# Second MLP product: token sums rewritten as 64-row half-contraction matmuls, paired on different PSUM banks and ordered by a hand-made semaphore

A Trainium2 kernel in Tile, reviewed for correctness before it was run.

## The reference

~~~python
import jax, jax.numpy as jnp
from jax import lax
import numpy as np
D_MODEL = 1024
BATCH = 1
SEQ = 1024
DEPTH = 1
GRID_W = 64
CTX_LEN = 256
MIX_WIDTH = D_MODEL
POOL_WIDTH = MIX_WIDTH // 2
N_POOL_GROUPS = 4
POOL_GROUP_DIM = POOL_WIDTH // N_POOL_GROUPS
POOL_WINDOWS = (2, 4, 8, 16)
ATTN_WIDTH = MIX_WIDTH - POOL_WIDTH
N_HEADS = 8
HEAD_DIM = ATTN_WIDTH // N_HEADS
NA_KH = 8
NA_KW = 16
NA_QB = 16
NA_KB = 32
NA_NCB = GRID_W // NA_QB
D_FF = 4 * D_MODEL
N_MOD = 6
EPS = 1e-6
kernel_name = 'hybrid_pool_natten_dit_block'
def _rmsnorm(x, g):
    x32 = x.astype(jnp.float32)
    y = x32 * lax.rsqrt(jnp.mean(x32 * x32, axis=-1, keepdims=True) + EPS)
    return (y * g.astype(jnp.float32)).astype(x.dtype)
def _modulate(x, gain, shift, scale):
    return _rmsnorm(x, gain) * (1 + scale) + shift
def _project(h, w_in_l):
    p = h @ w_in_l
    B, L, _ = p.shape
    u = p[..., :POOL_WIDTH]
    q, k, v = jnp.split(p[..., POOL_WIDTH:], 3, axis=-1)
    shp = (B, L, N_HEADS, HEAD_DIM)
    return u, q.reshape(shp), k.reshape(shp), v.reshape(shp)
def _pool_mixer(u, pool_w, pool_scale):
    B, L, _ = u.shape
    u32 = u.reshape(B, L, N_POOL_GROUPS, POOL_GROUP_DIM).astype(jnp.float32)
    cs = jnp.concatenate([jnp.zeros_like(u32[:, :1]), jnp.cumsum(u32, axis=1)], axis=1)
    t = jnp.arange(L)
    diffs = []
    for g, w in enumerate(POOL_WINDOWS):
        lo = w // 2
        hi = w - 1 - lo
        start = jnp.clip(t - lo, 0, L)
        end = jnp.clip(t + hi + 1, 0, L)
        count = (end - start).astype(jnp.float32)[None, :, None]
        diffs.append((cs[:, end, g] - cs[:, start, g]) / count - u32[:, :, g])
    d = jnp.stack(diffs, axis=2).astype(u.dtype)
    y = jnp.einsum('blgc,gcd->blgd', d, pool_w)
    return y.reshape(B, L, POOL_WIDTH) * pool_scale
def _na_column_tables():
    qcol = np.arange(GRID_W).reshape(NA_NCB, NA_QB)
    q_start = np.clip(qcol - NA_KW // 2, 0, GRID_W - NA_KW)
    kc0 = np.clip(np.arange(NA_NCB) * NA_QB - NA_KW // 2, 0, GRID_W - NA_KB)
    col_idx = kc0[:, None] + np.arange(NA_KB)
    kc = col_idx[:, None, :]
    mask = (kc >= q_start[:, :, None]) & (kc < q_start[:, :, None] + NA_KW)
    dc = np.clip(kc - qcol[:, :, None] + NA_KW - 1, 0, 2 * NA_KW - 2)
    return col_idx.astype(np.int32), mask, dc.astype(np.int32)
def _neighbourhood_attention(q, k, v, k_ctx, v_ctx, rpb):
    B, L, H, Dh = q.shape
    rows = L // GRID_W
    kh = min(NA_KH, rows)
    col_np, mask_np, dc_np = _na_column_tables()
    col_idx = jnp.asarray(col_np)
    col_mask = jnp.asarray(mask_np)[:, :, None, :]
    dc_idx = jnp.asarray(dc_np)[:, :, None, :]
    qg = q.reshape(B, rows, GRID_W, H, Dh)
    kg = k.reshape(B, rows, GRID_W, H, Dh)
    vg = v.reshape(B, rows, GRID_W, H, Dh)
    scale = Dh ** -0.5
    n_loc = kh * NA_KB
    def row_block(r):
        rs = jnp.clip(r - kh // 2, 0, rows - kh)
        q_r = lax.dynamic_index_in_dim(qg, r, axis=1, keepdims=False).reshape(B, NA_NCB, NA_QB, H, Dh)
        k_b = lax.dynamic_slice_in_dim(kg, rs, kh, axis=1)[:, :, col_idx]
        v_b = lax.dynamic_slice_in_dim(vg, rs, kh, axis=1)[:, :, col_idx]
        s_loc = jnp.einsum('bnqhd,brnkhd->bhnqrk', q_r, k_b).astype(jnp.float32) * scale
        dr_idx = rs + jnp.arange(kh) - r + (NA_KH - 1)
        bias = rpb[:, dr_idx[None, None, :, None], dc_idx]
        s_loc = jnp.where(col_mask, s_loc + bias.astype(jnp.float32), -jnp.inf)
        s_ctx = jnp.einsum('bnqhd,bkhd->bhnqk', q_r, k_ctx).astype(jnp.float32) * scale
        s = jnp.concatenate([s_loc.reshape(B, H, NA_NCB, NA_QB, n_loc), s_ctx], axis=-1)
        p = jax.nn.softmax(s, axis=-1).astype(v.dtype)
        p_loc = p[..., :n_loc].reshape(B, H, NA_NCB, NA_QB, kh, NA_KB)
        p_ctx = p[..., n_loc:]
        o = (jnp.einsum('bhnqrk,brnkhd->bnqhd', p_loc, v_b)
             + jnp.einsum('bhnqk,bkhd->bnqhd', p_ctx, v_ctx))
        return o.reshape(B, GRID_W, H, Dh)
    out = lax.map(row_block, jnp.arange(rows))
    return jnp.moveaxis(out, 0, 1).reshape(B, L, H * Dh)
def _context_attention(q, k, v):
    B, C, H, Dh = q.shape
    s = jnp.einsum('bqhd,bkhd->bhqk', q, k).astype(jnp.float32) * (Dh ** -0.5)
    p = jax.nn.softmax(s, axis=-1).astype(v.dtype)
    return jnp.einsum('bhqk,bkhd->bqhd', p, v).reshape(B, C, H * Dh)
def _sq_relu_mlp(h, w1, w2):
    return jnp.square(jax.nn.relu(h @ w1)) @ w2
def setup_inputs(seed: int = 0) -> dict:
    key = jax.random.key(seed)
    ks = jax.random.split(key, 17)
    D = D_MODEL
    nrm = jax.random.normal
    return {
        'x': nrm(ks[0], (BATCH, SEQ, D), jnp.float32),
        'c': nrm(ks[1], (BATCH, D), jnp.float32),
        'ctx': nrm(ks[2], (BATCH, CTX_LEN, D), jnp.float32),
        'c_ctx': nrm(ks[3], (D,), jnp.float32),
        'w_mod': nrm(ks[4], (DEPTH, D, N_MOD * D), jnp.float32) * (0.5 * D ** -0.5),
        'b_mod': nrm(ks[5], (DEPTH, N_MOD * D), jnp.float32) * 0.02,
        'g_pre_mix': 1.0 + 0.1 * nrm(ks[6], (DEPTH, D), jnp.float32),
        'g_post_mix': 1.0 + 0.1 * nrm(ks[7], (DEPTH, D), jnp.float32),
        'g_pre_mlp': 1.0 + 0.1 * nrm(ks[8], (DEPTH, D), jnp.float32),
        'g_post_mlp': 1.0 + 0.1 * nrm(ks[9], (DEPTH, D), jnp.float32),
        'w_in': nrm(ks[10], (DEPTH, D, POOL_WIDTH + 3 * ATTN_WIDTH), jnp.float32) * D ** -0.5,
        'pool_w': nrm(ks[11], (DEPTH, N_POOL_GROUPS, POOL_GROUP_DIM, POOL_GROUP_DIM), jnp.float32) * POOL_GROUP_DIM ** -0.5,
        'pool_scale': 1.0 + 0.1 * nrm(ks[12], (DEPTH, POOL_WIDTH), jnp.float32),
        'rpb': 0.1 * nrm(ks[13], (DEPTH, N_HEADS, 2 * NA_KH - 1, 2 * NA_KW - 1), jnp.float32),
        'w_out': nrm(ks[14], (DEPTH, MIX_WIDTH, D), jnp.float32) * MIX_WIDTH ** -0.5,
        'w_mlp_in': nrm(ks[15], (DEPTH, D, D_FF), jnp.float32) * D ** -0.5,
        'w_mlp_out': nrm(ks[16], (DEPTH, D_FF, D), jnp.float32) * D_FF ** -0.5,
    }
def reference(x, c, ctx, c_ctx, w_mod, b_mod, g_pre_mix, g_post_mix, g_pre_mlp, g_post_mlp,
              w_in, pool_w, pool_scale, rpb, w_out, w_mlp_in, w_mlp_out):
    for l in range(DEPTH):
        last = l == DEPTH - 1
        mod_x = (jax.nn.silu(c) @ w_mod[l] + b_mod[l])[:, None, :]
        mod_c = jax.nn.silu(c_ctx) @ w_mod[l] + b_mod[l]
        sh1, sc1, gt1, sh2, sc2, gt2 = jnp.split(mod_x, N_MOD, axis=-1)
        csh1, csc1, cgt1, csh2, csc2, cgt2 = jnp.split(mod_c, N_MOD, axis=-1)
        h_x = _modulate(x, g_pre_mix[l], sh1, sc1)
        h_c = _modulate(ctx, g_pre_mix[l], csh1, csc1)
        u_x, q_x, k_x, v_x = _project(h_x, w_in[l])
        u_c, q_c, k_c, v_c = _project(h_c, w_in[l])
        attn_x = _neighbourhood_attention(q_x, k_x, v_x, k_c, v_c, rpb[l])
        mix_x = jnp.concatenate([_pool_mixer(u_x, pool_w[l], pool_scale[l]), attn_x], axis=-1) @ w_out[l]
        x = x + gt1 * _rmsnorm(mix_x, g_post_mix[l])
        y_x = _sq_relu_mlp(_modulate(x, g_pre_mlp[l], sh2, sc2), w_mlp_in[l], w_mlp_out[l])
        x = x + gt2 * _rmsnorm(y_x, g_post_mlp[l])
        if not last:
            attn_c = _context_attention(q_c, k_c, v_c)
            mix_c = jnp.concatenate([_pool_mixer(u_c, pool_w[l], pool_scale[l]), attn_c], axis=-1) @ w_out[l]
            ctx = ctx + cgt1 * _rmsnorm(mix_c, g_post_mix[l])
            y_c = _sq_relu_mlp(_modulate(ctx, g_pre_mlp[l], csh2, csc2), w_mlp_in[l], w_mlp_out[l])
            ctx = ctx + cgt2 * _rmsnorm(y_c, g_post_mlp[l])
    return x
_drawn_inputs = setup_inputs
def setup_inputs(seed=0):
    import zlib
    import numpy as np
    out = dict(_drawn_inputs(seed))
    spreads = {}
    factors = {'rpb': 8.0}
    for name, (base, spread) in spreads.items():
        noise = np.random.default_rng([zlib.crc32(name.encode()), seed]).standard_normal(out[name].shape)
        drawn = base * np.exp(spread * noise) if base else spread * noise
        out[name] = __import__('jax').numpy.asarray(drawn.astype(out[name].dtype))
    for name, factor in factors.items():
        out[name] = (out[name] * factor).astype(out[name].dtype)
    return out
~~~

## The kernel before

This version passed the check below.

Parts that the change does not touch are left out, as marked.

~~~python
from contextlib import ExitStack, contextmanager
from itertools import chain, islice
import numpy as np
import concourse.bass as bass
import concourse.tile as tile
from concourse import mybir
from concourse.masks import make_identity
from concourse._compat import with_exitstack
F32 = mybir.dt.float32
F32R = mybir.dt.float32r
AF = mybir.ActivationFunctionType
ALU = mybir.AluOpType
PSUM = bass.MemoryType.PSUM
DRAM = bass.MemoryType.DRAM
P = 128
D = 1024
KT = D // P
SEQ = 1024
NT = SEQ // P
CTX = 256
GW = 64
NH = 8
HD = 64
KH, KW = 8, 16
ROWS = SEQ // GW
DFF = 4096
EPS = 1e-6
WINDOWS = (2, 4, 8, 16)
BIG = 3.0e38
QR, QC = 16, 8
NM = GW // QC
NLOC = 3 * P
NKEY = NLOC + CTX
TR, TC = 31, 31
ULEN = QR * TC - 7
# ... lines 36 to 64 left out
def hybrid_block(ctx, tc, x, ctx_in, w_mod, b_mod, gp1, gp2, w_in, pool_w, rpb, w_out, w1, w2, vectors,
# ... lines 66 to 68 left out
    const = ctx.enter_context(tc.tile_pool(name="const", bufs=1))
    wraw = ctx.enter_context(tc.tile_pool(name="wraw", bufs=4))
    whl = ctx.enter_context(tc.tile_pool(name="whl", bufs=8))
    act = ctx.enter_context(tc.tile_pool(name="act", bufs=33))
    small = ctx.enter_context(tc.tile_pool(name="small", bufs=1))
    dram = ctx.enter_context(tc.tile_pool(name="dram", bufs=1, space=DRAM))
    def cst(name, shape, dt=F32):
        return const.tile(shape, dt, tag=name, name=name)
    def sm(name, n, bufs=1):
        return small.tile([P, n], F32, tag=name.split("_")[0], name=name, bufs=bufs)
    def page(name, dt=F32):
        return act.tile([P, 1024], dt, tag="pg", name=name)
    @contextmanager
    def in_order(*engines):
# ... lines 83 to 87 left out
        for i in block.bb.instructions[n:]:
            if i.engine in engines:
                if i.engine in last:
                    tc.add_manual_dep(i, last[i.engine].name,
# ... lines 92 to 102 left out
    def mean_square(junk, src, ms):
        nc.scalar.activation(junk, src, AF.Square, scale=D ** -0.5, accum_out=ms)
    def rsqrt_of(name, ms, more=None):
        v = sm(f"v{name}", 1, 4)
        if more is None:
# ... lines 108 to 138 left out
    def load(name, src):
        raw = wraw.tile([P, 1024], F32, tag="raw", name=f"{name}w")
        nc.sync.dma_start(raw.rearrange("p (a b) -> p a b", b=src.shape[-1]), src)
        return raw
    def high_low(name, raw, factor=1.0):
        hi = whl.tile([P, 1024], F32R, tag="hl", name=f"{name}h")
        lo = whl.tile([P, 1024], F32R, tag="hl", name=f"{name}l")
        split(raw, hi, lo, factor)
        return hi, lo
    def add_to(to, more):
        nc.gpsimd.dma_start(to, more, accum_op=add)
    def pair(w, kk, c0, n):
        return w[2 * kk * P : (2 * kk + 2) * P, c0 : c0 + n].rearrange("(a p) f -> p a f", p=P)
    def wk(w, k, lo, c, n):
        return w[k // 2][lo][:, (k % 2) * 512 + c : (k % 2) * 512 + c + n]
    def three(ps, ahi, alo, bhi, blo, first, last, more=False):
        nc.tensor.matmul(ps, ahi, bhi, start=first, stop=False, skip_group_check=more)
        nc.tensor.matmul(ps, ahi, blo, start=False, stop=False, skip_group_check=more)
        nc.tensor.matmul(ps, alo, bhi, start=False, stop=last, skip_group_check=more)
    def modulated(tmp, name, src, scale, shift, hi, lo, n, on_act=False, kept=None):
        h = tmp.tile([P, 512], F32, tag="t", name=f"{name}t", bufs=7)[:, :n] if kept is None else kept
# ... lines 160 to 194 left out
    def mod_out(name, acc):
        gates[name] = dram.tile([1, D], F32, tag=f"g{name}", name=f"g{name}")
# ... lines 197 to 203 left out
    ps_t = ctx.enter_context(tc.tile_pool(name="ps_t", bufs=2, space=PSUM))
    def lasting(name):
        return ps_t.tile([P, 512], F32, tag="T", name=name)
    sx = cst("sx", [P, KT])
    a2, s2 = cst("a2", [P, KT]), cst("s2", [P, KT])
    with tc.tile_pool(name="ps1", bufs=6, space=PSUM) as ps1, tc.tile_pool(name="tmp1", bufs=3) as tmp:
        def bank(name):
            if name[:2] == "pm" or name in ("pxt1_0", "pxt0_2", "pxt1_7", "pct2", "pct3"):
                return lasting(name)
            return ps1.tile([P, 512], F32, tag="mm", name=name)
        def once(name, shape):
            return tmp.tile(shape, F32, tag=name, name=name, bufs=1)
        ET = mybir.EngineType
# ... lines 217 to 312 left out
        def mod_kept(q, pm):
            mr = tmp.tile([P, 256], F32, tag="mrow", name=f"mrow{q}", bufs=2)
# ... lines 315 to 360 left out
        wu0h, wu0l = (whl.tile([P, 1024], F32R, tag="hl", name=f"wu0{n}") for n in "hl")
# ... lines 362 to 407 left out
        def stored_sum(name, place, a, b):
            stored[name] = dram.tile([P, 4, 512], F32, tag=f"tok{name}", name=f"tok{name}")
# ... lines 410 to 417 left out
        combined = {(n, of): dram.tile([P, 5, 256], F32, tag=f"w{of}{n}", name=f"w{of}{n}")[:, :4]
# ... lines 419 to 486 left out
        kept_row = dram.tile([P, D], F32, tag="row", name="row")
# ... lines 488 to 508 left out
        pwh, pwl = (tmp.tile([P, 512], F32R, tag=f"pw{n}", name=f"pw{n}", bufs=1) for n in "hl")
        dT = []
        def pooled(g, up):
# ... lines 512 to 521 left out
            ed = tmp.tile([P, 16], F32, tag="ed", name=f"ed{g}", bufs=2)
# ... lines 523 to 573 left out
        def pool_out(g):
            y = pools[g] = page(f"y{g}")
            for b in range(2):
                ps = bank(f"py{g}_{b}")
                hi, lo = dT[g][b]
                gs = slice(g * P, (g + 1) * P)
                three(ps, pwh[:, gs], pwl[:, gs], hi, lo, True, True)
                nc.scalar.activation(y[:, b * 512 : (b + 1) * 512], ps, AF.Identity, scale=npcol[:, g : g + 1])
        def pool_mixed(g):
            mp = mix["A11"][g] = wraw.tile([P, 1024], F32R, tag="raw", name=f"mix0_{g}")
# ... lines 584 to 594 left out
        pool_order.__enter__()
        with tc.issue_after(last[ET.DVE]), tc.issue_after(last[ET.Activation]):
            for i in range(2):
                ps = bank(f"pvc{i}")
# ... lines 599 to 609 left out
        def token_raw(name):
            raw = [tmp.tile([P, 512], F32, tag="t", name=f"{name}r{i}", bufs=7) for i in range(4)]
# ... lines 612 to 627 left out
        def pair_split(i):
            n, of = pairs[i]
            scale = 1.0 if of == "K" else -HD ** -0.5
            weights[n, of] = high_low(f"w{of}{n}", raws.pop(i), scale if n == "B11" else -scale)
        rows = [("sc", 4, k) for k in range(4, KT)] + [("a", 2, k) for k in range(KT)]
        def row_load(i):
            raws[rows[i]] = mod_part(*rows[i])
        def row_sum(i):
            name, _, k = rows[i]
            if name not in accs:
                accs[name] = mod_begin(name, 2, page)
            mod_add(accs[name], raws.pop(rows[i]), sx, k)
        plan = ("ww", "wr", "wr", "wr", "r", "wr", "r", "wr", "r", "w", "", "wr", "", "wr", "r", "w", "r", "w", "", "w", "", "w")
        turns = {"w": iter([(pair_load, pair_split, i) for i in range(len(pairs))]),
                 "r": iter([(row_load, row_sum, i) for i in range(len(rows))])}
        ring = [next(turns[c]) for c in "".join(plan)]
        assert next(turns["r"], None) is None and next(turns["w"], None) is None
        loads, uses = iter(ring), iter(ring)
        def fetch(n=1):
            for get, _, i in islice(loads, n):
                get(i)
        def use(step):
            for _, put, i in islice(uses, len(plan[step + 1]) if step + 1 < len(plan) else 0):
                put(i)
                fetch()
        def seventh(ps, j, a, w, begin):
            hi, lo = w
            for k in range(4):
                o = k * 256 + j * P
                three(ps, hi[:, o : o + P], lo[:, o : o + P], *rows_of[a][k], begin and k == 0, k == 3, more=not begin)
        vp = [page(f"v{i}") for i in range(4)]
        sraw = {}
        for n, m in enumerate((4, 5, 6, 7, 0, 1, 2, 3)):
            ps = bank(f"pv{m}")
            token_group(ps, wgt, lat_tok(m // 4, m % 4))
# ... lines 663 to 667 left out
            if n == 1:
                with tc.issue_after(last[ET.SP]):
                    sraw["S2"] = token_raw("S2")
            if 3 <= n < 7:
# ... lines 672 to 692 left out
        def tables(j):
# ... lines 694 to 697 left out
            u = wraw.tile([P, 1024], F32, tag="raw", name="U0w") if j == 0 else page(f"U{j}")
            u = u.rearrange("p (e t) -> p e t", e=2)
            for e in range(2):
                base = rpb.offset + (2 * j + e) * TR * TC
                nc.sync.dma_start(u[:, e, :ULEN], bass.AP(tensor=rpb.tensor, offset=base,
                                                                 ap=[[TC, QR], [1, QC], [1, ULEN]]))
            for e in range(2):
# ... lines 705 to 744 left out
        def half_product(name, of, j, banks):
            a, w = operand[name]
            seventh(banks[j], j, a, weights[w, of], name not in ("P2", "P3", "P4"))
        products = [(n, of) for n in ("P1", "P2", "P6", "P5", "P3") for of in "KQ"] + [("P7", "K"), ("P4", "K")]
        pool_order.__exit__(None, None, None)
        with in_order(ET.PE, ET.Pool, ET.Activation, ET.DVE, ET.SP) as pooling:
            banks = {of: [bank(f"p{of}{j}") for j in range(2)] for of in "KQ"}
            use(-1)
            for step, (n, of, j) in enumerate([(n, of, j) for n, of in products for j in range(2)]):
                half_product(n, of, j, banks[of])
                use(step)
# ... lines 756 to 772 left out
    with (
        tc.tile_pool(name="ps_s", bufs=2, space=PSUM) as ps_s,
        tc.tile_pool(name="ps_o", bufs=1, space=PSUM) as ps_o,
        tc.tile_pool(name="att", bufs=1) as att,
    ):
# ... lines 778 to 780 left out
        pa, pz = (ps_o.tile([P, 512], F32, tag=n, name=n) for n in ("pa", "pz"))
        sides = (pa[:, 256:448], pz[:, :192])
        def scores(i):
# ... lines 784 to 787 left out
            q = qT[j][m // 4]
            cols = slice((m % 4) * P, (m % 4 + 1) * P)
            heads = [slice(e * HD, (e + 1) * HD) for e in range(2)]
            S = [ps_s.tile([P, 1024], F32, tag="S", name=f"S{j}_{m}_{e}") for e in range(2)]
            if inner:
# ... lines 793 to 795 left out
            for c0, keys in parts:
                for e, hs in enumerate(heads):
                    nc.tensor.matmul(S[e][:, c0 : c0 + keys.shape[1]], q[hs, cols], keys[hs], start=True, stop=True)
            halves = lambda a: a.rearrange("p (a b) -> p a b", a=2)
            for e in range(2):
                t = tabs[j % 2][e]
                sp = att.tile([P, NKEY], F32, tag="sp", name=f"sp{j}_{m}_{e}", bufs=6)[:, :n]
# ... lines 803 to 820 left out
        def share(i):
            ri = sm(f"ri_{i}", 2, 2)
            nc.vector.reciprocal(ri, sums[i])
            shares[i] = att.tile([P, P], F32, tag="ri", name=f"rb{i}", bufs=2)
            nc.vector.tensor_copy(shares[i].rearrange("p (e t) -> p e t", e=2),
                                  ri.rearrange("p (e o) -> p e o", o=1).to_broadcast([P, 2, HD]))
        def turn(i):
            inner = 0 < units[i][1] < NM - 1
            t = [bank(f"T{i}_{h}") for h in range(2)]
            turned[i] = t
            halves = [slice(h * HD, (h + 1) * HD) for h in range(2)]
            def both(to, src):
                for h, hs in enumerate(halves):
                    nc.tensor.transpose(to(h), src(hs), ident[hs, hs])
            both(lambda h: sides[h][:, :HD], lambda hs: shares[i][hs])
            for e in range(2 if inner else 0):
                both(lambda h: sides[h][:, (e + 1) * HD : (e + 2) * HD], lambda hs: probs[i, e][hs, 4 * P : 5 * P])
            for c in range(4):
                for e in range(2):
                    o = (4 * e + c) * HD
                    both(lambda h: t[h][:, o : o + HD], lambda hs: probs[i, e][hs, c * P : (c + 1) * P])
        def fifth_kept(i):
            n = (3 if 0 < units[i][1] < NM - 1 else 1) * HD
            fifths[i] = att.tile([P, 384], F32, tag="px", name=f"px{i}", bufs=4).rearrange("p (h t) -> p h t", h=2)
            for h in range(2):
                nc.scalar.copy(fifths[i][:, h, :n], sides[h][:, :n])
        def turn_kept(i, h, copy):
            if h == 0:
                turns[i] = page(f"pt{i}").rearrange("p (e i t) -> p e i t", e=2, i=4)
            copy(turns[i].rearrange("p e i t -> p (e i) t")[:, :, h * HD : (h + 1) * HD],
                 turned[i][h].rearrange("p (a t) -> p a t", a=8))
        def values(i):
# ... lines 853 to 856 left out
            else:
                o = 1 if m == 0 else 0
                vs = vc + vb[m + o - 1 : m + o + 1]
            cols = slice((i % 2) * P, (i % 2 + 1) * P)
            for c, v in enumerate(vs):
                for e in range(2):
                    f = (2 * j + e) * HD
                    nc.tensor.matmul(pa[e * HD : (e + 1) * HD, cols], v[:, f : f + HD],
                                     turns[i][:, e, c] if c < 4 else fifths[i][:, :, (e + 1) * HD : (e + 2) * HD],
                                     start=(c == 0), stop=(c == len(vs) - 1))
        def weighed(i):
            j, m = units[i]
            if m == 0:
                heads[j] = page(f"f{j}")
            to = heads[j].rearrange("p (m h t) -> p m h t", h=2, t=HD)[:, m, ::-1, ::-1]
            nc.vector.tensor_tensor(to, pa[:, (i % 2) * P : (i % 2 + 1) * P].rearrange("p (h t) -> p h t", h=2),
                                    fifths[i][:, :, :HD], mul)
        N = len(units)
        kks = (0, 1, 2, 3)
        raw_o, wo = {}, {}
        LOADS, HALVES = (8, 16, 26, 28), (12, 14, 20, 22, 32, 33, 33, 34)
# ... lines 878 to 881 left out
        def low():
            while lows:
                lows.pop(0)()
        def mixed_split(j):
            mp = mix["A12"][j] = page(f"mix0_{4 + j}", F32R)
            high(heads[j][:, :512], mp[:, :512], mp[:, 512:])
        def weight_split(n):
            kk, cs = kks[n // 2], slice(n % 2 * 512, n % 2 * 512 + 512)
            if n % 2 == 0:
                wo[kk] = [whl.tile([P, 1024], F32R, tag="hl", name=f"wo0_{kk}{x}") for x in "hl"]
# ... lines 892 to 897 left out
        mp1 = {}
        def out_sums(ps, a, w, t, begin):
            for k in range(4):
                mp = mix[a][k]
                three(ps, mp[:, t * P : (t + 1) * P], mp[:, 512 + t * P : 512 + (t + 1) * P],
                      wk(w, k, 0, 0, 512), wk(w, k, 1, 0, 512), begin and k == 0, k == 3, more=not begin)
        def out_kept(h, t, ps, jk):
            hs = slice(h * 512, (h + 1) * 512)
            if t not in mp1:
                mp1[t] = page(f"mp1_{t}")
            mean_square(jk, ps, ssm[h][:, t : t + 1])
# ... lines 909 to 918 left out
        def out_load(name, row, col, pool=None):
            raw = page(name) if pool is None else pool.tile([P, 1024], F32, tag="raw", name=name)
# ... lines 921 to 927 left out
        with in_order(ET.PE, ET.Activation, ET.DVE, ET.SP) as projected:
# ... lines 929 to 933 left out
            for i in range(N + 4):
                if i < N and units[i][1] == 2 and units[i][0] < 3:
                    tables(units[i][0] + 1)
                if i in LOADS:
                    weight_load(0, kks[LOADS.index(i)])
                if i == N:
                    t1 = [out_load(f"to1_{kk}w", kk, 1) for kk in (0, 1)]
                    b22 = [out_load(f"bo22_{kk}w", kk, 1) for kk in (2, 3)]
                    t3 = [out_load(f"to3_{kk}w", kk, 1) for kk in (2, 3)]
                    for to, kk in zip(t1, (0, 1)):
                        add_to(halved(to), out_block(kk, 0))
                if i == N - 2:
# ... lines 946 to 953 left out
                if i == 0:
                    gain = mod_gain(gp1, att.tile([P, 256], F32, tag="gp", name="gpa"), nc.sync)
# ... lines 956 to 968 left out
                if i in (5, 6):
                    for k in (2 * i - 10, 2 * i - 9):
                        nc.sync.dma_start(sa2[k], s3[k])
                if 8 < i < N and i % 8 == 7:
                    j = i // 8 - 1
                    add_to(heads[j][:, :512], sa2[j])
                low()
                if i > 0 and i % 8 == 0:
                    mixed_split(i // 8 - 1)
                for n, at in enumerate(HALVES):
                    if at == i:
                        weight_split(n)
                if i < N:
                    scores(i)
                else:
# ... lines 984 to 986 left out
                    if t % 2 == 0:
                        xs = ps_s.tile([P, 1024], F32, tag="S", name=f"pox{t}")
                        x += [xs[:, :512], xs[:, 512:]]
                    out_sums(x[t], "A11", wo, t, True)
                    nc.scalar.copy(s1[t], x[t])
                if 1 < i <= N + 1:
# ... lines 993 to 1024 left out
            junk = lambda t: att.tile([P, NKEY], F32, tag="sp", name=f"jo0_{t}", bufs=6)[:, :512]
# ... lines 1026 to 1034 left out
    with tc.tile_pool(name="ps2", bufs=6, space=PSUM) as ps2:
      def bank(name):
          if name[:3] == "phv" or name in ("poz_0", "poz_1") or name[:2] in ("px", "py") and name[-2:] in ("_3", "_7"):
              return lasting(name)
          return ps2.tile([P, 512], F32, tag="mm", name=name)
      with ExitStack() as tmp2:
        tmp = tmp2.enter_context(tc.tile_pool(name="tmp2", bufs=4))
        out_weights = lambda name, raw: [high_low(f"{name}_{i}", r) for i, r in enumerate(raw)]
        def out_junk(h, t):
            return tmp.tile([P, 512], F32, tag="t", name=f"jo{h}_{t}")
        def out_less(h, t, a, b):
            c = tmp.tile([P, 512], F32, tag="z", name=f"co{h}_{t}", bufs=7)
# ... lines 1047 to 1050 left out
        def out_gated(h, t, c):
            if t not in mp1:
                mp1[t] = page(f"mp1_{t}")
            hs = slice(h * 512, (h + 1) * 512)
            nc.vector.tensor_tensor(mp1[t][:, hs], c, G1[:, hs], mul)
        def out_bank_sums(name, a, w):
            ps = [bank(f"{name}_{t}") for t in range(4)]
            for t in range(4):
                out_sums(ps[t], a, w, t, True)
            return ps
        x1d = [dram.tile([P, D], F32, tag=f"x1_{t}", name=f"x1_{t}") for t in range(NT)]
        rows, root = {}, {}
        def row_load(t):
            rows[t] = page(f"xr{t}")
            nc.sync.dma_start(rows[t], xg[t])
        def row_root(t):
            root[t] = rsqrt_of(f"m_{t}", ssm[0][:, t : t + 1], ssm[1][:, t : t + 1])
        def row_added(t):
            xt = rows[t]
            nc.vector.scalar_tensor_tensor(xt, mp1[t], root[t], xt, mul, add)
            nc.gpsimd.dma_start(x1d[t], xt)
            if t < 4:
                row_squared(t)
        def row_squared(t):
            root[t] = sm(f"sx_{t}", 1, 4)
            mean_square(mp1[t], rows[t], root[t])
        def row_second(t):
            root[t] = rsqrt_of(f"n_{t}", root[t])
        def row_scaled(t):
            nc.vector.tensor_scalar_mul(mp1[t], rows[t], root[t])
        first_order = in_order(ET.PE)
        first = first_order.__enter__()
# ... lines 1083 to 1140 left out
        def transposed(b, kp):
            pts = []
            for o in range(2):
                k = 2 * kp + o
                pt = bank(f"px{b}_{k}")
                for i in range(4):
                    nc.tensor.transpose(pt[:, i * P : (i + 1) * P], mp1[4 * b + i][:, k * P : (k + 1) * P], ident)
                pts.append(pt)
            return pts
        def normal_pair(b, kp, pts, both=True):
            f = page(f"nf{b}_{kp}")
            a, d = (less_a2, less_s2) if b == (kp < 2) else (a2, s2)
            for o, pt in enumerate(pts):
                k = 2 * kp + o
                fo = f[:, o * 512 : (o + 1) * 512]
                if b and o and both:
                    nc.vector.tensor_scalar(fo, pt, a[:, k : k + 1], d[:, k : k + 1], mul, add)
                else:
# ... lines 1159 to 1173 left out
        def last_product():
            for t in range(2):
                out_sums(v[t], "A22", wt4, t, False)
            first_less(4)
            more()
            pts = transposed(0, 0)
            first_less(5)
            pair_made(0, pts)
            more()
            out_sums(v[2], "A22", wt4, 2, False)
            pts = transposed(0, 1)
            first_less(6)
            gate_steps(1, 6)
            pair_made(1, pts)
            more()
            out_sums(v[3], "A22", wt4, 3, False)
            pts = transposed(0, 2)
            first_less(7)
            pair_made(2, pts)
            pts = transposed(0, 3)
            more()
            pair_made(3, pts)
        def row_steps():
# ... lines 1197 to 1251 left out
        NF = DFF // P
        NPAIR = NF // 2
        EARLY, SPILLED = 10, 6
        hidd = {n: [dram.tile([P, 1024], F32, tag=f"hd{n}_{g}", name=f"hd{n}_{g}") for g in range(NPAIR // 2)]
                for n in ("A11", "A12", "A22", "S1", "S2", "S3", "S4")}
        s1d = [dram.tile([P, 512], F32, tag=f"s1_{p}", name=f"s1_{p}") for p in range(SPILLED)]
        NG = NPAIR // 2
        blocks = lambda v: v.rearrange("p (a f) -> p a f", a=4)
        def weight_parts(p, which):
# ... lines 1261 to 1263 left out
            else:
                raw = [blocks(load(f"wa{p}_{kh}", w1[kh * 512 : (kh + 1) * 512, p * 256 : (p + 1) * 256]
                                   .rearrange("(a p) f -> p a f", p=P))) for kh in range(2)]
                a = {(i, kh): raw[kh][:, :, i * P : (i + 1) * P] for i in range(2) for kh in range(2)}
            made = {}
            def combined(n, x, y, op):
                made[n] = blocks(tmp.tile([P, 512], F32, tag="t", name=f"{n}_{p}"))
                nc.vector.tensor_tensor(made[n], x, y, op)
            for n in which:
                if n == "S2":
                    combined("S1", a[1, 0], a[1, 1], add)
                    combined("S2", made["S1"], a[0, 0], sub)
                elif n == "S3":
                    combined("S3", a[0, 0], a[1, 0], sub)
                elif n == "S4":
                    combined("S4", made["S2"], a[0, 1], sub)
                k = {"A11": (0, 0), "A12": (0, 1), "A22": (1, 1)}.get(n)
                src = a[k] if k else made[n]
                w = whl.tile([P, 1024], F32R, tag="hl", name=f"wp{n}_{p}")
                step_split(src, blocks(w[:, :512]), blocks(w[:, 512:]), -1.0 if n in ("A12", "A22") else 1.0)
                yield w
        def product(ps, w, name, begin):
            for k in range(4):
                hi, lo = (t[:, (k % 2) * 512 : (k % 2) * 512 + 512] for t in tok[name, k // 2])
                three(ps, w[:, k * P : (k + 1) * P], w[:, 512 + k * P : 512 + (k + 1) * P], hi, lo,
                      begin and k == 0, k == 3, more=not begin)
        def part(name):
            return tmp.tile([P, 512], F32, tag="z", name=name, bufs=7)
# ... lines 1292 to 1318 left out
        coming_parts, ready = chain(early_sequence(), sequence()), []
        def more():
            ready.extend(islice(coming_parts, 1))
        def step(ps, name, begin):
            more()
            product(ps, ready.pop(0), name, begin)
            flush()
        def first_kept(p, x):
# ... lines 1327 to 1335 left out
        def first_sum(p):
            x = bank(f"phx{p}")
            step(x, "B11", True)
            return x, first_kept(p, x)
        def second_kept(p, x):
# ... lines 1341 to 1368 left out
        def block_pair(p, ahead, final=False):
# ... lines 1370 to 1375 left out
            if p < SPILLED:
                u2 = s1 = spilled.pop()
            else:
                u2 = part(f"u2_{p}")
            y = bank(f"phy{p}")
            step(y, "T2", True)
            nc.vector.tensor_tensor(u2, y, s1, add)
            z = bank(f"phz{p}")
            step(z, "T1", True)
            c22 = part(f"c22_{p}")
            nc.scalar.copy(c22, z)
            ahead()
            v = bank(f"phv{p}")
            step(v, "T3", True)
            nc.vector.tensor_tensor(c22, v, c22, sub)
            nc.vector.tensor_tensor(c22, c22, u2, add)
            squared(c22, c22)
            defer(keep, "A22", p, c22)
            if p >= EARLY:
                r11 = second_sum(p, x)
            if not final:
                ahead()
            step(z, "B22", False)
# ... lines 1399 to 1429 left out
        def wcols(name, i, h, g):
            return columns(wraw.tile([P, 1024], F32, tag="raw", name=f"{name}_{g}"), i, h, g)
# ... lines 1432 to 1435 left out
        def hidden(name, g, early=False):
            if early:
                r = wraw.tile([P, 1024], F32, tag="raw", name=f"hr{name}_{g}")
            else:
                r = tmp.tile([P, 1024], F32, tag="h", name=f"hr{name}_{g}", bufs=4)
            nc.sync.dma_start(r, hidd[name][g])
            return split_pages(f"hh{name}_{g}", r)
        def operands(name, g, made=None):
            made = made or high_low
            if name == "P1":
                t1[g] = columns(page(f"b11_{g}"), 0, 0, g)
                return hidden("A11", g, g <= AHEAD + 1), made(f"b11_{g}", t1[g])
            if name == "P2":
                return hidden("A12", g), made(f"b21_{g}", wcols("b21", 1, 0, g))
            if name == "P6":
                b12, b22 = wcols("b12", 0, 1, g), wcols("b22", 1, 1, g)
                nc.vector.tensor_tensor(t1[g], b12, t1[g], sub)
                t2[g] = page(f"t2_{g}")
                nc.vector.tensor_tensor(t2[g], b22, t1[g], sub)
                return hidden("S2", g), made(f"t2_{g}", t2[g])
            if name == "P5":
                return hidden("S1", g), made(f"t1_{g}", t1[g])
            if name == "P7":
                b12, b22 = wcols("b12", 0, 1, g), wcols("b22", 1, 1, g)
                nc.vector.tensor_tensor(b12, b22, b12, sub)
                return hidden("S3", g), made(f"t3_{g}", b12)
            if name == "P3":
                return hidden("S4", g), made(f"b22_{g}", wcols("b22", 1, 1, g))
            b21 = wcols("b21", 1, 0, g)
            nc.vector.tensor_tensor(b21, b21, t2[g], sub)
            return hidden("A22", g), made(f"t4_{g}", b21)
        AHEAD = 3
        items = [("P1", g) for g in range(NG)]
        for a, b in (("P6", "P2"), ("P7", "P5")):
            items += [(n, g) for g in range(NG) for n in (a, b)]
        items += [(n, g) for g in range(NG // 2) for n in ("P4", "P3")] + [("P3", g) for g in range(NG // 2, NG)]
        items += [("P4", g) for g in range(NG // 2, NG)]
        made = {}
        coming = list(items)
        def prepare():
            i = coming.pop(0) if coming else None
            if i:
                made[i] = operands(*i, split_pages if i in (("P4", NG - 2), ("P4", NG - 1)) else None)
        early = {}
        two_sums = page("s1")
        with tc.issue_after(added[ET.DVE]), tc.issue_after(added[ET.Activation]), in_order(ET.Activation, ET.DVE) as first_part:
            last_product()
            stepwise.append(True)
            between, xs, ending = row_steps(), {}, None
            for p in range(0, EARLY, 2):
                for sum in (1, 2):
                    for q in (p, p + 1):
                        if ending:
                            ending()
                        caught_up()
                        if (q, sum) == (5, 2):
                            between = second_steps(*second_half())
                        if sum == 1:
                            xs[q] = bank(f"phx{q}")
                        step(xs[q], "B11" if sum == 1 else "B21", sum == 1)
                        next(between, None)
                        if sum == 1:
                            ending = lambda q=q: early.update({q: first_kept(q, xs[q])})
                        else:
                            ending = lambda q=q: second_kept(q, xs[q])
            ending()
            caught_up()
            for _ in between:
                caught_up()
            caught_up()
            stepwise.clear()
        with tc.issue_after(first_part[ET.Activation]), tc.issue_after(first_part[ET.DVE]):
            reload(0)
            block_pair(0, lambda: None)
        row_b, acc_b = mod_sum("b", 5, page, sx), []
        for p in range(1, NPAIR - 1):
            block_pair(p, lambda: acc_b.extend(islice(row_b, 1 if p >= EARLY else 0)))
        assert next(row_b, None) is None
        first_order.__exit__(None, None, None)
        fixed.append(True)
        with tc.issue_after(first[ET.PE]), in_order(ET.PE, ET.Activation, ET.DVE, ET.SP):
            block_pair(NPAIR - 1, prepare, final=True)
            tmp2.close()
            tmp = tmp2.enter_context(tc.tile_pool(name="tmp3", bufs=4))
            def four(name):
                return [bank(f"{name}_{t}") for t in range(4)]
            def halves(name):
                both = [page(f"{name}{i}") for i in range(2)]
                return [both[t // 2][:, (t % 2) * 512 : (t % 2) * 512 + 512] for t in range(4)]
            def token_sums(ps, t, groups, first, last, more):
                n = 2 * len(groups)
                for j in range(n):
                    a, w = groups[j // 2]
                    o = (j % 2) * 512
                    three(ps[t], a[0][:, o + t * P : o + (t + 1) * P], a[1][:, o + t * P : o + (t + 1) * P],
                          w[0][:, o : o + 512], w[1][:, o : o + 512], first and j == 0, last and j == n - 1, more=more)
            def group(ps, name, g, more=False, last=False):
                prepare()
                for t in range(4):
                    token_sums(ps, t, [made.pop((name, g)) if t == 3 else made[name, g]], g == 0 and not more,
                               last or g == NG - 1, more)
            sq = [sm(f"sy{h}", NT) for h in range(2)]
            rows = {}
            def half(m, h):
                return rows[m][:, h * 512 : (h + 1) * 512]
            def gated(m, h, src, root=False):
                jk = tmp.tile([P, 512], F32, tag="t", name=f"jy{h}_{m}", bufs=3)
                mean_square(jk, src, sq[h][:, m : m + 1])
                rs = rsqrt_of(f"y_{m}", sq[0][:, m : m + 1], sq[1][:, m : m + 1]) if root else None
                nc.vector.tensor_tensor(half(m, h), src, G2[:, h * 512 : (h + 1) * 512], mul)
                return rs
            ending = []
            def end():
                for m, rs, xt, cuts in ending:
                    for c in range(cuts):
                        cs = slice(c * D // cuts, (c + 1) * D // cuts)
                        nc.vector.scalar_tensor_tensor(xt[:, cs], rows[m][:, cs], rs, xt[:, cs], mul, add)
                        nc.sync.dma_start(og[m][:, :, cs], xt[:, cs])
                ending.clear()
            def finish(m, h, src, xt, cuts, more=None):
                if more is not None:
                    c = tmp.tile([P, 512], F32, tag="t", name=f"c{m}", bufs=3)
                    nc.vector.tensor_tensor(c, src, more, add)
                    src = c
                end()
                ending.append((m, gated(m, h, src, True), xt, cuts))
            pg = bank("pgb")
            x = four("pyx")
            for g in range(NG):
                if g == 1:
                    gain = mod_gain(gp2, page("gpb")[:, :256], nc.gpsimd)
                if g == 3:
                    mod_gate("b", acc_b[-1], gain, lambda name: pg)
                    mod_out("b", acc_b[-1])
                group(x, "P1", g)
            s1 = halves("s1")
            for t in range(4):
                nc.scalar.copy(s1[t], x[t])
            y = four("pyy")
            for g in range(NG):
                group(y, "P6", g)
                if g == NG // 2:
                    G2 = gate_page("b")
                if g == NG - 1:
                    u2 = halves("u2")
                    for t in range(4):
                        nc.vector.tensor_tensor(u2[t], y[t], s1[t], add)
                group(x, "P2", g, more=True)
            for t in range(4):
                rows[t] = page(f"row{t}")
                gated(t, 0, x[t])
            v, z = four("pyv"), four("pyz")
            for g in range(NG):
                group(v, "P7", g)
                if g == NG - 1:
                    for t in range(4):
                        rows[4 + t] = page(f"row{4 + t}")
                        nc.vector.tensor_tensor(half(4 + t, 1), v[t], u2[t], add)
                group(z, "P5", g)
            s5 = halves("s5")
            for t in range(4):
                nc.scalar.copy(s5[t], z[t])
            for g in range(NG // 2):
                group(v, "P4", g, more=True, last=(g == NG // 2 - 1))
                group(z, "P3", g, more=True)
                c = half(4 + g, 1)
                nc.vector.tensor_tensor(c, c, s5[g], add)
                gated(4 + g, 1, c)
            for g in range(NG // 2, NG - 2):
                group(z, "P3", g, more=True)
            while coming:
                prepare()
# ... lines 1608 to 1610 left out
            for m in range(4):
                xts[m] = wraw.tile([P, 1024], F32, tag="raw", name=f"xo{m}")
# ... lines 1613 to 1616 left out
            for t in range(4):
                token_sums(z, t, [made["P3", g] for g in (NG - 2, NG - 1)], False, True, True)
                finish(t, 1, z[t], xts[t], 1, u2[t])
            for t in range(4):
                token_sums(v, t, [made["P4", g] for g in range(NG // 2, NG)], False, True, True)
                finish(4 + t, 0, v[t], xts[4 + t], 1 + (t == 3))
            end()
_OUT = ((1, SEQ, D), "float32")
def kernel(x, c, ctx, c_ctx, w_mod, b_mod, g_pre_mix, g_post_mix, g_pre_mlp, g_post_mlp,
# ... lines 1626 to 1640 left out
    args = [nc.dram_tensor(f"in_{n}", a.shape, mybir.dt.from_np(a.dtype), kind="ExternalInput").ap()
            for n, a in ins.items()]
    args.append(nc.dram_tensor("out_0", (SEQ, D), F32, kind="ExternalOutput").ap())
# ... lines 1644 to 1648 left out
~~~

## The change

The change splits every 128-row contraction in `group` into two 64-row halves, so that two matmuls on different row tiles of the PE array can run side by side. Within a phase the lower half accumulates into one token block's bank and the upper half into another's; later phases exchange the banks, so each block receives both halves. A semaphore named `crossed`, counted against a running phase number, keeps one row tile from entering a bank until the other row tile has finished its earlier writes there. The three high/low products and the accumulation flags keep their meaning.

~~~diff
--- before.py
+++ after.py
@@ -1528,13 +1528,26 @@
                     a, w = groups[j // 2]
                     o = (j % 2) * 512
                     three(ps[t], a[0][:, o + t * P : o + (t + 1) * P], a[1][:, o + t * P : o + (t + 1) * P],
                           w[0][:, o : o + 512], w[1][:, o : o + 512], first and j == 0, last and j == n - 1, more=more)
+            phases, crossed = [0], tc.alloc_semaphore("crossed")
             def group(ps, name, g, more=False, last=False):
                 prepare()
-                for t in range(4):
-                    token_sums(ps, t, [made.pop((name, g)) if t == 3 else made[name, g]], g == 0 and not more,
-                               last or g == NG - 1, more)
+                a, w = made.pop((name, g))
+                begin, end = g == 0 and not more, last or g == NG - 1
+                for n, tokens in enumerate(((0, 1), (2, 3), (1, 0), (3, 2))):
+                    if phases[0] > 1:
+                        nc.tensor.wait_ge(crossed, phases[0])
+                    for j in range(2):
+                        o = j * 512
+                        for i, (al, wl) in enumerate(((0, 0), (0, 1), (1, 0))):
+                            for rows, t in zip((slice(0, HD), slice(HD, P)), tokens):
+                                mm = nc.tensor.matmul(ps[t], a[al][rows, o + t * P : o + (t + 1) * P], w[wl][rows, o : o + 512],
+                                                      start=begin and n < 2 and j + i == 0,
+                                                      stop=end and n > 1 and j == 1 and i == 2, skip_group_check=True)
+                                if n == 1 and rows.start and j == 0 and i == 2:
+                                    mm.then_inc(crossed, 1)
+                    phases[0] += 1
             sq = [sm(f"sy{h}", NT) for h in range(2)]
             rows = {}
             def half(m, h):
                 return rows[m][:, h * 512 : (h + 1) * 512]
~~~

## The check

The check is the build for the chip, then a run in the instruction-level simulator with its race detector on. The run must end, and the outputs must be finite and agree with the reference within bounds. The ways it can end:

A. it passes
B. a data race: two accesses to the same memory (SBUF, PSUM or DRAM) that nothing orders, a PSUM bank conflict among them
C. a semaphore race: a wait that different increments can meet, or an increment or clear that is not ordered with a wait and can change what the wait sees
D. deadlock or hang: instructions wait on each other for ever, whether the build finds the cycle, the simulator stops, or the run times out
E. NaN or inf turns up in an output or on the way
F. wrong values: finite, but they differ from the reference by more than the check allows
G. a read of memory that was never written or still holds another tile's data, or an access out of bounds
H. the build refuses the kernel: no space, an operand or instruction that the hardware rules do not allow, or a check of the builder such as low-precision accumulation
I. the chip stops the program with an error

## The review, before the run

**Semaphore `crossed`: increments against waits.** This comes first because all the ordering is hand-made.

The waiter is the PE: `if phases[0] > 1: nc.tensor.wait_ge(crossed, phases[0])`. The only incrementer is also the PE: `if n == 1 and rows.start and j == 0 and i == 2: mm.then_inc(crossed, 1)`. `phases[0] += 1` stands inside the loop over `n`, so it advances four times per call of `group`.

Trace of the first call, `group(x, "P1", 0)`:
- n=0: `phases[0]` is 0, so there is no wait. `n == 1` is false, so there is no increment. The phase count becomes 1.
- n=1: `phases[0]` is 1, so there is no wait. `rows.start` is 64 only for the upper half, so exactly one matmul increments. `crossed` becomes 1 and the phase count becomes 2.
- n=2: `phases[0]` is 2, so the PE waits for `crossed >= 2`. The value is 1.

The next increment in the program is at n=1 of the following group, behind this wait on the same in-order engine. No other code names `crossed`. The enclosing `in_order(ET.PE, ET.Activation, ET.DVE, ET.SP)` keeps the PE stream in code order, so a later increment cannot be moved ahead.

Over the whole run there are 8 groups each of P1, P6, P2, P7 and P5, four of P4, and six of P3. That makes 50 calls and 200 phases. The last wait asks for 199 while only 50 increments exist.

The threshold fits one increment per phase. A mid-phase increment in phase p-1 would then show that phase p-2 is complete, and within one call, or between consecutive calls on the same `ps`, p-2 is the phase that last used the same two banks. The term `n == 1` removes three of every four increments. This line deserves the least trust.

**PSUM banks between row tiles.** Phases 0 and 1 touch `ps[0]`, `ps[1]` and then `ps[2]`, `ps[3]`, each bank from one row tile only. Nothing collides before the first wait. The Trainium skill's page on PSUM says that different row tiles may not access one bank at the same time; phases 2 and 3 are where that matters, and they are never reached.

**Accumulation flags.** `start=begin and n < 2 and j + i == 0` gives each of the four banks exactly one start, on its first matmul. `stop` falls in n=2 and n=3, again once per bank. P2, P4 and P3 pass `more=True`, so `begin` is false and they add. Safe.

**Sums.** Each token gets rows 0–63 and rows 64–127 once each, with products (0,0), (0,1), (1,0), the same three as `three`. The column slices match `token_sums`. Safe.

**Operands.** The 64-row slices start at partition 0 or 64 on both operands. The attention scores already use 64-row slices `q[hs, cols]` and `keys[hs]`. A float32r matmul at row 64 is a small doubt for the builder.

**Names and lifetimes.** `rows` and `end` are local to `group` and do not disturb the outer `rows` dictionary or the `end()` function. `made.pop` now comes first, but `a` and `w` hold the tiles. The P3 and P4 groups consumed later by `token_sums` never pass through `group`. Safe.

**Builder.** `tc.alloc_semaphore`, a bare `wait_ge` and a `then_inc` beside Tile's own semaphores could be refused. Nothing shown says so, and the API is used plainly.

**Downstream.** The PE stops in the first P1 group, so `nc.scalar.copy(s1[t], x[t])` and all output work behind it never becomes ready. No output is compared. Wrong values would need the run to end.

Chances: A 2%, B 2%, C 2%, D 87%, E 0.5%, F 1%, G 0.5%, H 4.5%, I 0.5%.

Forecast: D

## The result

The version deadlocked.

~~~text
DeadlockException: Deadlock detected!
Tile b11_4h_7788 (needed by I-7790, InstTensorCopy from kernel.py::116) is waiting for a slot of tag 'hl' of pool 'whl' (bufs=8); all of that tag's slots are held by b11_0h_7599, b11_0l_7600, b11_1h_7678, b11_1l_7679, b11_2h_7698, b11_2l_7699, b11_3h_7721, b11_3l_7722.
If the tiles on a line above must be live at the same time, raise bufs= for their tag or give some of them another tag.
  line 1657, in kernel: with tile.TileContext(nc) as tc:
~~~

## The repair

A later version passed the same check. Against the failing version:

~~~diff
--- before.py
+++ after.py
@@ -1523,36 +1523,41 @@
                 both = [page(f"{name}{i}") for i in range(2)]
                 return [both[t // 2][:, (t % 2) * 512 : (t % 2) * 512 + 512] for t in range(4)]
             def token_sums(ps, t, groups, first, last, more):
                 n = 2 * len(groups)
                 for j in range(n):
                     a, w = groups[j // 2]
                     o = (j % 2) * 512
                     three(ps[t], a[0][:, o + t * P : o + (t + 1) * P], a[1][:, o + t * P : o + (t + 1) * P],
                           w[0][:, o : o + 512], w[1][:, o : o + 512], first and j == 0, last and j == n - 1, more=more)
-            phases, crossed = [0], tc.alloc_semaphore("crossed")
+            crossings = {}
+            def after(i, before):
+                tc.add_manual_dep(i.ins, before.ins.name,
+                                  mybir.DependencyInfo(mybir.DependencyClass.Sync, mybir.DependencyReason.DATA),
+                                  reason="rows of the array")
             def group(ps, name, g, more=False, last=False):
                 prepare()
                 a, w = made.pop((name, g))
                 begin, end = g == 0 and not more, last or g == NG - 1
                 for n, tokens in enumerate(((0, 1), (2, 3), (1, 0), (3, 2))):
-                    if phases[0] > 1:
-                        nc.tensor.wait_ge(crossed, phases[0])
+                    crossing = crossings.pop((id(ps), n % 2), None)
                     for j in range(2):
                         o = j * 512
                         for i, (al, wl) in enumerate(((0, 0), (0, 1), (1, 0))):
                             for rows, t in zip((slice(0, HD), slice(HD, P)), tokens):
                                 mm = nc.tensor.matmul(ps[t], a[al][rows, o + t * P : o + (t + 1) * P], w[wl][rows, o : o + 512],
                                                       start=begin and n < 2 and j + i == 0,
                                                       stop=end and n > 1 and j == 1 and i == 2, skip_group_check=True)
-                                if n == 1 and rows.start and j == 0 and i == 2:
-                                    mm.then_inc(crossed, 1)
-                    phases[0] += 1
+                                if crossing:
+                                    after(mm, crossing)
+                                    crossing = None
+                    crossings[id(ps), n % 2] = nc.gpsimd.nop()
+                    after(crossings[id(ps), n % 2], mm)
             sq = [sm(f"sy{h}", NT) for h in range(2)]
             rows = {}
             def half(m, h):
                 return rows[m][:, h * 512 : (h + 1) * 512]
             def gated(m, h, src, root=False):
                 jk = tmp.tile([P, 512], F32, tag="t", name=f"jy{h}_{m}", bufs=3)
                 mean_square(jk, src, sq[h][:, m : m + 1])
                 rs = rsqrt_of(f"y_{m}", sq[0][:, m : m + 1], sq[1][:, m : m + 1]) if root else None
                 nc.vector.tensor_tensor(half(m, h), src, G2[:, h * 512 : (h + 1) * 512], mul)
~~~

## Why

**The fault.** The semaphore `crossed` is raised less often than its waits require. The lines are:

- `if phases[0] > 1: nc.tensor.wait_ge(crossed, phases[0])`
- `if n == 1 and rows.start and j == 0 and i == 2: mm.then_inc(crossed, 1)`
- `phases[0] += 1`

The last line runs four times per call of `group`, the increment once. In the first call the phases n=0 and n=1 have no wait, and n=1 gives one increment. Phase n=2 then waits for 2 with `crossed` at 1. The next increment stands at n=1 of the following call, behind this wait on the same engine. Over the 50 calls the waits climb to 199 against 50 increments.

**From there to the message.** A P1 operand takes two slots of tag `hl`, through `high_low` with the name `b11_{g}`. With `bufs=8`, four operands fill the tag, and these are the listed holders, g = 0 to 3. The waiter `b11_4h` is the high part of the fifth operand.

In code order the holder comes first: the last readers of `b11_0` in the shown code are the matmuls of `group(x, "P1", 0)`. The waiter is made by the fifth `prepare()`. `AHEAD = 3` suggests three calls before the first group, which puts the fifth at the head of `group(x, "P1", 1)`. The calls inside `block_pair` are partly left out, so this place is not certain.

Either way `b11_4h` needs one of the two slots of `b11_0`. Those come free only after all four phases of group 0, and phases 2 and 3 stand behind the wait that cannot be met. The readers of `b11_1` to `b11_3` come later still on PE. The preparing engines run ahead until all eight slots are taken, and the copy into `b11_4h` is where the build stops.

So the printed advice to raise `bufs=` would not cure this. More slots would only move the stop to a later tile, or to the wait itself (not run).

**The repair.** It deletes the semaphore, the counter, the bare wait and the `then_inc`; that removes the deadlock. In their place, `crossings[id(ps), n % 2] = nc.gpsimd.nop()` depends on the last matmul of a phase. The first matmul of the next phase on the same banks depends on that nop, through `add_manual_dep` with `DependencyClass.Sync`.

The key is right: phases 0 and 2 share `ps[0]` and `ps[1]`, phases 1 and 3 share `ps[2]` and `ps[3]`. The scheduler sees these edges and makes the waits itself, so no threshold is counted by hand. The ordering between row tiles is kept, so this is a cure and not a silencing of the check.

The 64-row slices, the start and stop flags, `skip_group_check=True` and the early `made.pop` are the same in the failing and the passing version. They are not the cause.

**What is not settled.** The message never names `crossed`. That the builder held PE at this wait because of its value is an inference, which fits the holders exactly. The repair drops the hand-made semaphore altogether, so it does not separate a short count from a bare wait that the scheduler cannot resolve at all.

The smallest change of the arithmetic is to drop `n == 1` from the increment's condition. Each phase then gives one increment, and before phase p the count reaches p (not run).

## On a chip

Yes: if the instructions were emitted as written, PE would wait in its first P1 group for a value that only its own later matmuls could supply, and the kernel would never return. This rests on the count in the code and on the Trainium skill's page on debugging hangs, which lists unsatisfiable semaphore waits among the causes of a hang; no chip run is shown.

## The review in hindsight

The review chose the right letter, and the deciding step was the trace of the first call: "n=2: `phases[0]` is 2, so the PE waits for `crossed >= 2`. The value is 1." It looked for another incrementer, found none, and saw that the next increment lies behind the wait on the same engine.

One flaw is real: it did not follow the stall back to the operand slots. Under "Downstream" it names only `nc.scalar.copy(s1[t], x[t])` and the output work as what stays blocked. The shown lines `tag="hl"`, `bufs=8` and the two tiles per `high_low` give room for four P1 operands. The fifth would therefore ask for a slot of `b11_0` while group 0 was stuck. That count would have pointed to a slot deadlock on tag `hl`, and to the tile the message names.

The refusal by the builder, given 4.5% in all, did not come about: the reported stop is the slot deadlock.

## What to carry to other kernels

When a change adds a semaphore by hand, write down the counter used as the threshold and the number of increments, trip by trip. If the threshold outgrows the increments inside one loop, a wait comes that no increment ahead of it can meet; when the waiting engine is also the only one that increments, that wait cannot end.

A slot deadlock reported at build can be the echo of such a wait. Find the last reader of the oldest holder and ask what keeps that reader from running, before raising `bufs`.
